# A change to a kernel

A Trainium2 kernel in raw Bass. Each change is traced through the code before it is run; then its result is given, and at the end why.

## The inputs

From the reference program:

~~~python
D_MODEL = 1024
BATCH = 1
SEQ = 512
DEPTH = 2
CONF_WIDTH = 512
CONF_KERNEL = 31
SC_WIDTH = 512
SC_KERNEL = 3
MLA_HEADS = 8
QK_NOPE = 64
QK_ROPE = 32
V_HEAD = 64
Q_LORA = 384
KV_LORA = 256
MLA_WIDTH = MLA_HEADS * V_HEAD
ROPE_THETA = 10000.0
Q_BLOCK = 128
N_BRANCH = 3
LN_EPS = 1e-5
RMS_EPS = 1e-6
DEEPNORM_ALPHA = (2 * DEPTH) ** 0.25
DEEPNORM_BETA = (8 * DEPTH) ** -0.25
ADA_SCALE = 0.5
IN_SIZES = (2 * CONF_WIDTH, CONF_WIDTH, 3 * SC_WIDTH, SC_WIDTH, Q_LORA, KV_LORA, QK_ROPE, MLA_WIDTH, N_BRANCH * D_MODEL)
D_IN = 2 * CONF_WIDTH + CONF_WIDTH + 3 * SC_WIDTH + SC_WIDTH + Q_LORA + KV_LORA + QK_ROPE + MLA_WIDTH + N_BRANCH * D_MODEL
CTX_LEN = 256
GRID_W = 64
N_MIXERS = 2
EXPAND = 2
D_INNER = EXPAND * D_MODEL
MLSTM_HEADS = 4
MLSTM_HEAD_DIM = D_INNER // MLSTM_HEADS
CHUNK = 64
CONV_K = 3
FOURIER_GROUPS = 8
FOURIER_GROUP_DIM = D_INNER // FOURIER_GROUPS
N_MLSTM_LAYERS = (DEPTH + 1) // 2
N_FOURIER_LAYERS = DEPTH // 2
EPS = 1e-6
H = MLSTM_HEADS
def setup_inputs(seed=0):
    out = dict(first_inputs(seed))
    for name, value in second_inputs(seed + 1).items():
        if name != "x":
            out[name + "_2"] = value
    return out
def setup_inputs(seed=0):
    import zlib
    import numpy as np
    out = dict(_drawn_inputs(seed))
    spreads = {}
    factors = {'b_ada': 8.0,
     'conv_a_w': 2.808,
     'conv_a_b': 8.0,
     'ln_a_g': 8.0,
     'ln_a_b': 8.0,
     'q_norm_g': 8.0,
     'kv_norm_g': 8.0,
     'w_uq': 8.0,
     'w_ukv': 4.372,
     'w_c_out': 4.558,
     'm_conv_b_2': 3.446,
     'm_b_i_2': 8.0}
    for name, (base, spread) in spreads.items():
        noise = np.random.default_rng([zlib.crc32(name.encode()), seed]).standard_normal(out[name].shape)
        drawn = base * np.exp(spread * noise) if base else spread * noise
        out[name] = __import__('jax').numpy.asarray(drawn.astype(out[name].dtype))
    for name, factor in factors.items():
        out[name] = (out[name] * factor).astype(out[name].dtype)
    return out
~~~

## The kernel

This version passes the check below. Parts that the changes do not touch are left out, as marked.

~~~python
from contextlib import ExitStack
import numpy as np
import concourse.bass as bass
from concourse import mybir
F32 = mybir.dt.float32
F32R = mybir.dt.float32r
I32 = mybir.dt.int32
ACT = mybir.ActivationFunctionType
ALU = mybir.AluOpType
AX = mybir.AxisListType.X
D = 1024
KT = D // 128
S = 512
L1 = 2
# ... lines 15 to 20 left out
LN_EPS, RMS_EPS = 1e-5, 1e-6
THETA = 10000.0
SM_SCALE = (NOPE + ROPE) ** -0.5
# ... lines 24 to 28 left out
MH = 4
# ... lines 30 to 35 left out
BLK = 1024
POOL_PIECE = 256
RING = 3
# ... lines 39 to 41 left out
ADA_PARTS = 3 * D // S
PER_LAYER = 87
PER_HEAD_A, PER_HEAD_B = 9, 12
BASE_A = L1 * PER_LAYER
# ... lines 46 to 68 left out
        self.n, self.at, self.known = 0, {}, known
# ... lines 70 to 76 left out
        assert label not in self.at, label
        self.at[label] = self.n
    def when(self, *label):
        return self.known[label] if self.known is not None else 1
def program(nc, io, known):
    ctx = ExitStack()
    with ctx:
        base = (nc.sbuf_base + 63) // 64 * 64
        names = [0]
        def at(offset, shape, dtype=F32):
            names[0] += 1
            return nc.alloc_sbuf_tensor_at(f"t{names[0]}_{offset}", list(shape), dtype, offset=base + offset)
        def sem(name):
            return ctx.enter_context(nc.semaphore(name))
        KB = 1024
        R_H, R_U, R_W = 0, 16 * KB, 48 * KB
        R_ADA, R_L, R_B = 84 * KB, 92 * KB, 122 * KB
        R_T, R_Q, R_V, R_C = 138 * KB, 148 * KB, 180 * KB, 196 * KB
        T = 2 * KB
        x = at(R_H, [128, KT, S])
        uH, uL = at(R_U, [128, KT, S], F32R), at(R_U + 16 * KB, [128, KT, S], F32R)
# ... lines 98 to 123 left out
        tmp = [at(R_T + T * i, [128, S]) for i in range(5)]
# ... lines 125 to 127 left out
        sq_t = (tmp[0], tmp[1], tmp[4])
# ... lines 129 to 135 left out
        ident, mask, ones = (at(R_C + T + 512 * i, [128, 128]) for i in range(3))
# ... lines 137 to 142 left out
        ada = at(o_small + 384, [128, 5, 3 * KT])
# ... lines 144 to 149 left out
        o_acc = o_small
        ada_acc = [at(R_ADA + 2 * T + T * k, [128, S]) for k in range(2)]
        ada_turned = at(o_acc, [128, S])
        ada_quarters = at(o_acc + T, [128, 14 * 16])
        fold = at(o_acc + T + 896, [128, 128])
        o_small += 2 * T
        assert base + o_small <= nc.sbuf_usable_end, o_small
        banks = [ctx.enter_context(nc.psum_tensor(f"bank{i}", [128, 512], F32)) for i in range(8)]
        x_park = nc.dram_tensor("x_park", [KT, 128, S], F32, kind="Internal").ap()
        pe_done, act_done, dve_done = sem("pe_done"), sem("act_done"), sem("dve_done")
# ... lines 160 to 162 left out
        shift_landed, scale_landed = ([[sem(f"{n}_landed{g}{half}") for half in range(2)] for g in range(4)] for n in ("shift", "scale"))
# ... lines 164 to 166 left out
        x_landed = [sem(f"x_landed{i}") for i in range(KT)]
        x_parked, x_front_back, x_back, out_stored = sem("x_parked"), sem("x_front_back"), sem("x_back"), sem("out_stored")
        cH2, cL2 = at(84 * KB, [128, KT, CTX], F32R), at(92 * KB, [128, KT, CTX], F32R)
# ... lines 170 to 176 stand in the diff
        xm_f = [at((166 + 3 * i) * KB, [128, SEQ]) for i in range(2)]
        gate_v = [at(172 * KB + 256 * i, [128, NC, 16]) for i in range(2)]
        gate_zero = at(172 * KB + 512, [32, 128])
# ... lines 180 to 198 left out
        g_G = at(o_acc, [128, SEQ])
# ... lines 200 to 241 left out
        PIECES = ((0, CTX), (CTX, CTX + S // 2), (CTX + S // 2, SEQ))
# ... lines 243 to 247 left out
        A_ORDER = [("gates", 0), *(("x", 0, c) for c in range(NC))]
# ... lines 249 to 258 left out
        AB = {key: BASE_A + i for i, key in enumerate(A_ORDER)}
# ... lines 260 to 271 left out
        FB = {key: BASE_F + i for i, key in enumerate(F_ORDER)}
# ... lines 273 to 280 left out
        W_BANK = (0, 1, 6, 7)
        def O_BANK(h): return 0 if h else 1
        def Z_BANK(h): return 1 if h else 0
# ... lines 284 to 290 stand in the diff
        def V(name, l=0, j=0, n=1):
            return vec[:, VEC[name, l] + j:VEC[name, l] + j + n]
        block = ctx.enter_context(nc.Block())
# ... lines 294 to 326 left out
        def _(sp):
            def first_block(b):
                sp.dma_start(raw_of(b)[:], io["blocks"][b]).then_inc(own_landed if b in own_raw else raw_landed[b % RING], 16)
            def first_shift(g, half):
                tiles = io["w_ada"][8 * (g // 2) + 4 * half:8 * (g // 2) + 4 * half + 4].rearrange("t p c -> p t c")
                sp.dma_start(ada_first[g][SHIFT][half][:], tiles[:, :, W_ADA * (g % 2):W_ADA * (g % 2 + 1)]).then_inc(shift_landed[g][half], 16)
            def first_x(j):
                sp.dma_start(x[:, j, :], io["x"][j]).then_inc(x_landed[j], 16)
            def first_scale(g, half):
                tiles = io["w_ada"][16 + 8 * (g // 2) + 4 * half:16 + 8 * (g // 2) + 4 * half + 4].rearrange("t p c -> p t c")
                sp.dma_start(ada_first[g][SCALE][half][:], tiles[:, :, W_ADA * (g % 2):W_ADA * (g % 2 + 1)]).then_inc(scale_landed[g][half], 16)
# ... lines 338 to 375 left out
            for l in range(L1):
                first, last = PER_LAYER * l, PER_LAYER * (l + 1)
# ... lines 378 to 393 left out
            for n, key in enumerate(F_ORDER):
# ... lines 395 to 398 left out
                else:
                    first, cols = B_FU(key[1]), slice(BLK // 2 * key[2], BLK // 2 * (key[2] + 1))
# ... lines 401 to 405 left out
        def _(pool):
# ... lines 407 to 420 left out
            def key_rope_low(b):
                pool.wait_ge(weights_hi, b + 1)
                high, raw = (w[:].rearrange("p (t c) -> p t c", c=128) for w in (hi_of(b), raw_of(b)))
                for t in (0, KT // 2):
                    tiles = slice(t, t + KT // 2)
# ... lines 426 to 436 left out
            first = B_UKV(0) // RING
            for l in range(L1):
# ... lines 439 to 450 left out
                first = B_UKV(l) // RING + 1
# ... lines 452 to 468 left out
        def _(act):
            split = [0]
            def split_to(n):
                while split[0] < min(n, NBLOCKS):
                    b = split[0]
                    if b in own_raw:
                        act.wait_ge(own_landed, 16)
                    elif b in FOLDED:
                        act.wait_ge(dve_done, Dn("folded", *FOLDED[b]))
                    elif b % RING == 0 and b:
                        act.wait_ge(raw_landed[0], 16 * (b // RING))
                    else:
                        act.wait_ge(raw_landed[b % RING], 16 * (b // RING + 1))
                    if b - RING in GATE_BLOCKS:
                        act.wait_ge(dve_done, Dn("gate_w", GATE_BLOCKS[b - RING]))
                    elif b >= 2 * RING:
                        act.wait_ge(pe_done, P("block", b - (2 * RING if b < 3 * RING else RING)))
                    if b in UKV_BLOCKS:
                        act.activation(w_hi[b % RING][:].rearrange("p (t h c) -> p t h c", t=2, h=HEADS),
                                       by_head(w_raw[b % RING]).rearrange("p h t c -> p t h c"), ACT.Copy).then_inc(weights_hi, 1)
                    else:
                        act.activation(hi_of(b)[:], raw_of(b)[:], ACT.Copy).then_inc(weights_hi, 1)
                    split[0] += 1
            def first_scale(half):
                tiles = io["w_ada"][16 + 4 * half:16 + 4 * half + 4].rearrange("t p c -> p t c")
# ... lines 494 to 514 left out
            def layer_out(l, j):
                act.wait_ge(dve_done, Dn(l, "x_norm", j))
                act.activation(x[:, j, :], x[:, j, :], ACT.Identity, bias=V("ln_b", l, j)).then_inc(act_done, a(l, "y", j))
# ... lines 518 to 529 left out
                    act.activation(tmp[j % n][:, 0:cols], tiles[:, j, :], ACT.Square).then_inc(act_done, a(*label, "sq", j))
# ... lines 531 to 536 left out
            def norm_std(cols, n, label, tmp=tmp, bank=3):
                act.wait_ge(pe_done, P(*label, "sq", n - 1))
                if cols == S:
                    cols = S // 4
                act.activation(tmp[2][:, 0:cols], banks[bank][:, 0:cols], ACT.Sqrt, bias=eps_rms[:], scale=1.0 / (128 * n))\
                    .then_inc(act_done, a(*label, "std"))
# ... lines 543 to 546 left out
            for l in range(L1):
# ... lines 548 to 615 left out
                def exp_unit():
# ... lines 617 to 625 left out
                    act.activation(prob[:, u % 2, 0:n], banks[3 + u % 2][:, 0:n], ACT.Exp, bias=nb[:, u % 2:u % 2 + 1],
                                   scale=SM_SCALE, accum_out=rs[:, u % 4:u % 4 + 1]).then_inc(act_done, a(l, "exp", u))
# ... lines 628 to 693 left out
                for j in range(NA):
                    def mid(j=j):
# ... lines 696 to 700 left out
                        act.activation(tmp[0][:], banks[j % 2][:], ACT.Tanh, scale=0.5).then_inc(act_done, a(l, "ag", j))
                        split_to(B_AG(l) + j + 1 + RING)
                    units(24 + j, mid)
                for j in range(NA):
                    def mid(j=j):
                        act.wait_ge(pe_done, P(l, "cg", j))
                        act.wait_ge(dve_done, Dn(l, "csilu", j - 1) if j else Dn(l, "ag", NA - 1))
                        act.activation(tmp[0][:], banks[j % 2][:], ACT.Tanh, scale=0.5).then_inc(act_done, a(l, "cg", j))
# ... lines 709 to 713 left out
                def c_high(j):
# ... lines 715 to 717 left out
                    act.activation(cH[:, j, :], c_silu[:, j, :], ACT.Copy, scale=0.5).then_inc(act_done, a(l, "cH", j))
# ... lines 719 to 729 left out
                for j in range(NA):
                    act.wait_ge(dve_done, Dn(l, "a_cent", j))
                    act.activation(a_sq_t[j], a_acc[:, j, :], ACT.Square).then_inc(act_done, a(l, "a_sq", j))
                o_pair(15)
                act.wait_ge(pe_done, P(l, "a_sq", NA - 1))
                act.activation(tmp[2][:, 0:128], banks[3][:, 0:128], ACT.Sqrt, bias=eps_ln[:], scale=1.0 / WA).then_inc(act_done, a(l, "a_std"))
# ... lines 736 to 739 left out
                for j in range(NA):
# ... lines 741 to 746 left out
                    act.activation(tmp[j % 2][:], a_acc[:, j, :], ACT.Tanh, scale=0.5).then_inc(act_done, a(l, "a_tanh", j))
                merge_gate(0, 2)
                for j in range(NA):
                    act.wait_ge(dve_done, Dn(l, "a_out", j))
                    act.activation(aH[:, j, :], a_acc[:, j, :], ACT.Copy, scale=0.25).then_inc(act_done, a(l, "aH", j))
# ... lines 752 to 757 left out
                for q in range(4):
# ... lines 759 to 764 left out
                    for n in range(6):
                        act.wait_ge(pe_done, P(l, "yb", 2 * q + n // 3, n % 3))
                        split_to(B_Y(l) + 9 * q + 6 + (n + 1) // 2 + RING)
                        if n >= 4:
# ... lines 769 to 771 left out
                            act.activation(mH[:, j, :], sig[3 * c][:], ACT.Copy, scale=0.5).then_inc(act_done, a(l, "mH", j))
                for j in range(KT):
# ... lines 774 to 779 left out
                    if l < L1 - 1:
# ... lines 781 to 787 left out
                    if j == 4:
                        norm_std(CTX, KT, ("nc",), ctx_tmp, 4)
                    if j in (5, 6):
                        for i in CONTEXT_PART[j]:
                            norm_high(cH2, i, CTX, ada[:, 3, i:i + 1], ("nc",), ctx_tmp)
                if l < L1 - 1:
                    root_ahead()
                for j in range(KT):
                    act.wait_ge(dve_done, Dn(l, "x_cent", j))
                    if j >= 3:
                        act.wait_ge(pe_done, P(l, "x_sq", j - 3))
                    act.activation(sq_t[j % 3][:], x[:, j, :], ACT.Square).then_inc(act_done, a(l, "x_sq", j))
                if l == L1 - 1:
                    for i in CONTEXT_PART[7]:
# ... lines 802 to 818 stand in the diff
                act.wait_ge(pe_done, P("xm", h, c))
                if n >= 2:
                    act.wait_ge(xm_parked[c % 2], 16 * (n // 2))
# ... lines 822 to 831 left out
                split_to(AB["x", h, c] + 1 + RING)
            def pads(h, c):
                n, b = NC * h + c, xm_f[c % 2]
                act.wait_ge(dve_done, Dn("conv", *divmod(n - 2, NC)) if n >= 2 else Dn("frames"))
# ... lines 836 to 838 left out
            def first_taps(c):
                acc, w = c_acc[c % 2], lambda k: V("m_conv_w", 0, 9 * c + k)
# ... lines 841 to 844 left out
                act.activation(acc[:, 0:CTX], line_pad[c % 2][:, 0:CTX], ACT.Identity, bias=V("m_conv_b", 0, c), scale=w(3)).then_inc(act_done, a())
                act.activation(acc[:, CTX:].rearrange("p (r w) -> p r w", w=GW), grid_pad[c % 2][:, 0:GR, 0:GW], ACT.Identity,
                               bias=V("m_conv_b", 0, c), scale=w(0)).then_inc(act_done, a("first_taps", c))
# ... lines 848 to 856 left out
            def last_input():
                def tanh(n):
                    lo, hi = PIECES[n]
                    act.activation(c_sig[:, lo:hi], c_acc[1][:, lo:hi], ACT.Tanh).then_inc(act_done, a("last_tanh", n))
                def high(n):
                    lo, hi = PIECES[n]
                    act.wait_ge(dve_done, Dn("last", n))
                    act.activation(xcH[:, 3, lo:hi], c_acc[1][:, lo:hi], ACT.Copy).then_inc(act_done, a("last_high", n))
# ... lines 865 to 999 left out
            for h in range(MH):
# ... lines 1001 to 1006 left out
                def weights_dir(i):
# ... lines 1008 to 1010 left out
                    for k in range(2):
                        bias = m_cols[:, i, k, 4 * k + h:4 * k + h + 1]
# ... lines 1013 to 1207 left out
        def _(dve):
            def wd(*label):
                dve.wait_ge(dve_done, Dn(*label) if label else cd.n)
            def wa(*label):
                dve.wait_ge(act_done, A(*label))
            def wp(*label):
                dve.wait_ge(pe_done, P(*label))
# ... lines 1215 to 1235 left out
            def ada_folded(row, bias, first, n, slot):
                for m in range(4):
                    part, at = slice(32 * m, 32 * (m + 1)), 16 * slot
                    dve.tensor_tensor(ada[part, row, first:first + n], banks[7][part, at + m:at + 4 * n:4],
                                      V("b_ada", bias, first, n)[part, :], ALU.add).then_inc(dve_done, d())
# ... lines 1241 to 1269 left out
            def scaled_vectors():
                for l in range(L1):
                    for name, n in (("conv_a_w", NA * TAPS_A), ("conv_b_w", NA * TAPS_B)):
                        dve.tensor_scalar(V(name, l, 0, n), V(name, l, 0, n), 0.5, None, ALU.mult).then_inc(dve_done, d())
                for name, n, by in (("m_conv_w", 16 * 9, 0.5), ("m_conv_b", 16, 0.5), ("m_skip", 16, 2.0)):
                    dve.tensor_scalar(V(name, 0, 0, n), V(name, 0, 0, n), by, None, ALU.mult).then_inc(dve_done, d())
# ... lines 1276 to 1294 left out
            def first_out(g):
# ... lines 1296 to 1298 left out
                shift, scale = (banks[7][:, at:at + 64:32] for at in (128, 192))
                dve.tensor_tensor(ada[:, 0, 2 * g:2 * g + 2], shift, V("b_ada", 0, 2 * g, 2), ALU.add).then_inc(dve_done, d())
                dve.tensor_tensor(scale1[:, 0, 2 * g:2 * g + 2], scale, scale1[:, 1, 2 * g:2 * g + 2], ALU.add).then_inc(dve_done, d("first_out", g))
            def first_low(j):
# ... lines 1303 to 1308 left out
                low(uL[:, j, :], tmp[U_TMP[j % 3]][:], uH[:, j, :], 0, "uL", j)
            dve.wait_ge(first_vec_landed, 16)
            dve.tensor_scalar(scale1[:, 1, :], V("b_ada", 0, KT, KT), 1.0, None, ALU.add).then_inc(dve_done, d())
# ... lines 1312 to 1316 left out
            def add_square(label, ring, total, j):
                n = len(ring)
                wa(*label, "sq", j)
                wd()
                dve.tensor_tensor(total[:], ring[0][:] if j == 1 else total[:], ring[j % n][:], ALU.add).then_inc(dve_done, d(*label, "added", j))
            def norm_scales(row, g):
                wd()
                dve.tensor_scalar(scale1[:, 0, :], ada[:, row, KT:2 * KT], 1.0, None, ALU.add).then_inc(dve_done, d())
                wd()
                dve.tensor_tensor(scale1[:, 1, :], scale1[:, 0, :], V("norm_g", 0, KT * g, KT), ALU.mult).then_inc(dve_done, d())
            def norm_recip(cols, label, tmp=tmp):
                wa(*label, "std")
                if cols == S:
                    dve.reciprocal(tmp[2][:, 0:S // 4], tmp[2][:, 0:S // 4]).then_inc(dve_done, d(*label, "rstd"))
                    wp(*label, "spread")
# ... lines 1332 to 1343 stand in the diff
                        wa(*ready(j))
                    dve.scalar_tensor_tensor(tmp[3 + j % 2][:, 0:cols], tiles[:, j, :], scale1[:, 1, j:j + 1],
                                             rstd[:] if rstd else tmp[2][:, 0:cols], ALU.mult, ALU.mult).then_inc(dve_done, d(*label, "scaled", j))
                    if j > js[0]:
# ... lines 1348 to 1354 stand in the diff
                gate = ada[:, l, 2 * KT:3 * KT]
                wd()
                dve.tensor_scalar(gate, gate, 1.0 / ALPHA, None, ALU.mult).then_inc(dve_done, d())
            def input_scales(l):
                wd()
                dve.tensor_scalar(scale1[:, 1, :], ada[:, l, KT:2 * KT], 1.0, None, ALU.add).then_inc(dve_done, d())
                wd()
                dve.tensor_tensor(scale1[:, 0, :], scale1[:, 1, :], V("ln_g", l - 1, 0, KT), ALU.mult).then_inc(dve_done, d())
                wd()
                dve.tensor_tensor(scale1[:, 1, :], scale1[:, 1, :], V("ln_b", l - 1, 0, KT), ALU.mult).then_inc(dve_done, d())
                wd()
                dve.tensor_tensor(scale1[:, 1, :], scale1[:, 1, :], ada[:, l, 0:KT], ALU.add).then_inc(dve_done, d(l, "input_scales"))
            def clear_gates():
# ... lines 1368 to 1375 stand in the diff
                cd.also("frames")
            def spread_gates(h):
                b = AB["gates", h]
                dve.wait_ge(weights_lo, b + 1)
                if h >= 2:
                    wp("gate_k", h - 2, NC - 1)
                wd()
                parts = [w[b % RING][:, 0:12 * 16].bitcast(F32).rearrange("p (t g) -> p t g", g=16) for w in (w_hi, w_lo)]
                for n, v in enumerate(parts):
                    for k in range(2):
                        o = 64 * n + 32 * k
                        dve.tensor_copy(gate_w[h % 2][:, :, o:o + 8], v[:, 0:2 * NC, 8 * k:8 * k + 8]).then_inc(dve_done, d())
                dve.tensor_tensor(gate_v[h % 2][:], parts[0][:, 2 * NC:, :], parts[1][:, 2 * NC:, :], ALU.add).then_inc(dve_done, d())
                cd.also("gate_w", h)
            for l in range(L1):
# ... lines 1391 to 1400 left out
                for j in range(KT + 1 if l else 0):
# ... lines 1402 to 1406 left out
                    if j:
                        wa(l, "uH", j - 1)
                        dve.scalar_tensor_tensor(uL[:, j - 1, :], tmp[U_TMP[(j - 1) % 3]][:], scale1[:, 1, j - 1:j], uH[:, j - 1, :].bitcast(F32),
                                                 ALU.add, ALU.subtract).then_inc(dve_done, d(l, "uL", j - 1))
# ... lines 1411 to 1415 left out
                dve.reciprocal(tmp[2][:, 0:128], tmp[2][:, 0:128]).then_inc(dve_done, d(l, "q", "rstd"))
# ... lines 1417 to 1437 left out
                dve.reciprocal(tmp[0][:], tmp[0][:]).then_inc(dve_done, d())
# ... lines 1439 to 1463 left out
                def max_unit():
# ... lines 1465 to 1473 left out
                    dve.tensor_reduce(mx[:, u % 2:u % 2 + 1], s[:, 0:(i + 1) * 128], AX, ALU.max).then_inc(dve_done, d())
# ... lines 1475 to 1477 left out
                def row_recip(u):
# ... lines 1479 to 1481 left out
                    dve.reciprocal(ri[:, u % 2:u % 2 + 1], rs[:, u % 4:u % 4 + 1]).then_inc(dve_done, d(l, "rsum", u))
# ... lines 1483 to 1570 left out
                dve.reciprocal(tmp[2][:, 0:128], tmp[2][:, 0:128]).then_inc(dve_done, d(l, "a", "rstd"))
# ... lines 1572 to 1613 left out
                if l + 1 < L1:
# ... lines 1615 to 1618 left out
                for j in range(KT):
                    if j == KT // 2:
                        dve.wait_ge(x_back, 16 * (KT // 2) * (l + 1))
                    wp(l, "wo", j)
                    held = x if j < KT // 2 else x_old
                    dve.scalar_tensor_tensor(x[:, j, :], banks[j % 2][:], ada[:, l, 2 * KT + j:2 * KT + j + 1], held[:, j, :], ALU.mult, ALU.add)\
                        .then_inc(dve_done, d(l, "r", j))
                    if 0 < j < KT - 1:
                        wd()
                        dve.tensor_tensor(tmp[3][:], x[:, 0, :] if j == 1 else tmp[3][:], x[:, j, :], ALU.add).then_inc(dve_done, d(l, "r_sum", j))
# ... lines 1629 to 1655 stand in the diff
                acc = c_acc[c % 2]
                grid = acc[:, CTX:].rearrange("p (r w) -> p r w", w=GW)
                line = acc[:, 0:CTX]
                n = NC * h + c
                on_act = h == 0 and c
                if on_act and first == 0:
                    wa("first_taps", c)
                elif n >= 2 and first == 0:
                    dve.wait_ge(xc_low, n - 1 if n < 5 else n - 2)
                    dve.wait_ge(xc_parked[c % 2], 16 * (n // 2))
                if first == 0 and not on_act:
# ... lines 1667 to 1672 left out
                for out, src, k in order[first:last]:
# ... lines 1674 to 1676 left out
                    if opens:
                        dve.tensor_scalar(out, src, w(k), bias, ALU.mult, ALU.add).then_inc(dve_done, d())
# ... lines 1679 to 1686 left out
            def last_piece(n):
                lo, hi = PIECES[n]
# ... lines 1689 to 1691 left out
            def last_low(n):
                lo, hi = PIECES[n]
# ... lines 1694 to 1711 left out
            for h in range(MH):
# ... lines 1713 to 1732 left out
                for e in range(NC):
                    latents, context = KEY_BANK[e % 2]
                    wa("kcH", h, e)
                    for k, (bank, lo, hi) in enumerate(((banks[latents], CTX, SEQ), (banks[context], 0, CTX))):
                        dve.scalar_tensor_tensor(kL[:, e, lo:hi], bank[:, 0:hi - lo], DH ** -0.5, kH[:, e, lo:hi].bitcast(F32),
                                                 ALU.mult, ALU.subtract).then_inc(dve_done, d("kL", h, e, k))
# ... lines 1739 to 1758 left out
            dve.scalar_tensor_tensor(g_lf[0:8, :], g_z[0:8, :], 0.0, g_e[0:8, :], ALU.min, ALU.subtract).then_inc(dve_done, d())
# ... lines 1760 to 1764 left out
            for k in range(2):
                for op, src, dst in ((ALU.add, g_lf, g_F[k]), (ALU.max, None, g_M[k])):
# ... lines 1767 to 1772 left out
                    last = 0.0
                    for s_v, o_v, one in zip(spans(k, src), spans(k, dst), (g_one[0:8, 0:CTX], g_one[0:8, CTX:])):
                        dve.tensor_tensor_scan(o_v, one, s_v, last, ALU.mult, op).then_inc(dve_done, d())
                        wd()
                        last = dst[0:8, CTX - 1:CTX] if k == 0 else dst[0:8, 0:1]
            cd.also("g_G")
            wp("cols")
            cols = banks[4][:, 0:128].rearrange("p (i k r) -> p i k r", i=4, k=4)
# ... lines 1781 to 1925 left out
            def fold_tokens(k):
                y, e, o, shift, n = y32[:, k, :], e_t[:, k, :], d_t[:, k, :], ada[:, 4, k:k + 1], S // 2
# ... lines 1928 to 1940 left out
            def turned_low(k):
                wa("eoH", k)
                cols = slice(128 * k, 128 * (k + 1))
# ... lines 1944 to 2053 left out
        def _(pe):
# ... lines 2055 to 2058 left out
            def w_at(b, s):
                h, lo = hi_of(b), lo_of(b)
# ... lines 2061 to 2090 left out
            def first_chunks(out, b, labels, ready, xh=uH, xl=uL):
                for k in range(KT):
                    pe.wait_ge(dve_done, ready(k))
# ... lines 2094 to 2101 left out
            def first_four(banks, labels):
                def step(k, n):
                    pe.wait_ge(dve_done, Dn(0, "uL", k))
# ... lines 2105 to 2131 left out
            def fold_quarters(l):
                pe.wait_ge(dve_done, Dn("ada_quarters", l))
                n = 16 * (11, 13)[l]
# ... lines 2135 to 2144 stand in the diff
                    row = ident[:, 32 * j:32 * j + 1].to_broadcast([128, 32])
                    for m in range(4):
                        mm = pe.matmul(bank[32 * m:32 * (m + 1), 128 * j:128 * (j + 1)], row, quarters[:, 0:128], start=True, stop=True)
                mm.then_inc(pe_done, p(*label, "spread"))
            def keep_busy(bank, n):
                for _ in range(n):
                    pe.matmul(banks[bank][:], ones[:], vec[:, 0:512], start=True, stop=True)
            def context_tile(c, ks):
                b = AB["x", 0, c]
                pe.wait_ge(weights_lo, b + 1)
                for k in ks:
                    pe.wait_ge(dve_done, Dn("nc", "uL", k))
                    product(banks[2 + c][:, 0:CTX], *w_at(b, k), cH2[:, k, :], cL2[:, k, :], k == 0, k == KT - 1)
            def norm_sums(js, cols, label, tmp=tmp, bank=3):
                for j in js:
                    pe.wait_ge(act_done, A(*label, "sq", j))
                    if tmp is sq_t:
                        sum_quarters(banks[bank], sq_t[j % 3], j == 0, j == KT - 1, (*label, "sq", j))
                        continue
                    tile = tmp[j % 2]
                    pe.matmul(banks[bank][:, 0:cols], ones[:], tile[:, 0:cols], start=(j == 0), stop=(j == KT - 1))\
                        .then_inc(pe_done, p(*label, "sq", j))
            def sums_of_two(label, total, square):
                pe.wait_ge(dve_done, Dn(*label, "added", KT - 2))
                sum_quarters(banks[3], total, True, False, (*label, "sq_first"))
                pe.wait_ge(act_done, A(*label, "sq", KT - 1))
# ... lines 2171 to 2192 left out
            for l in range(L1):
# ... lines 2194 to 2223 left out
                for h in range(1, HEADS):
# ... lines 2225 to 2227 left out
                    tiles = [(B_UQ(l) + (3 * h + k) // 8, (3 * h + k) % 8, qnH[:, k, :], qnL[:, k, :]) for k in range(3)]
# ... lines 2229 to 2351 left out
                merge(0, 1, lambda: spread(banks[3], tmp[2], (l, "a")))
# ... lines 2353 to 2371 left out
                            chunk(banks[2 + n % 5][:], [(b, 4 * half + i, xh[:, i, :], xl[:, i, :]) for i in range(NA)],
                                  (l, "yb", jj, k), (b,) if half else ())
                pe.wait_ge(act_done, A(l, "mg", KT - 1, 2))
# ... lines 2375 to 2380 stand in the diff
                pe.wait_ge(dve_done, Dn(l, "r_sum", KT - 2))
                sum_rows(banks[6], tmp[3][:], 2, 0, (l, "x_mean_first"))
                if l == L1 - 1:
                    context_tile(0, range(3))
# ... lines 2385 to 2395 stand in the diff
                    pe.wait_ge(*f)
                pe.wait_ge(weights_lo, b + 1)
                for n, s in enumerate(slots):
# ... lines 2399 to 2401 left out
                    first, last = n == 0, n == len(slots) - 1
                    product(banks[latents][:], wh, wl, *lat(n), first, last)
                    mm = product(banks[context][:, 0:CTX], wh, wl, *con(n), first, last)
# ... lines 2405 to 2407 left out
            def gate(kt, lat, con, label, free):
                for f in free:
                    pe.wait_ge(*f)
                h, last = label[1], label == ("gate_k", MH - 1, NC - 1)
                w = gate_w[h % 2][:, kt, :]
                for n in range(2):
                    pe.matmul(banks[7][0:GATE_ROWS, :], w, lat[n], start=False, stop=(last and n == 1))
                    mm = pe.matmul(banks[6][0:GATE_ROWS, 0:CTX], w, con[n], start=False, stop=(last and n == 1))
# ... lines 2416 to 2422 stand in the diff
                if h == 0:
                    free = [(act_done, A("xm", 0, 0))] if c == 3 else []
                elif h == 1 and c < 3:
# ... lines 2426 to 2434 left out
                pair(AB["x", h, c], range(KT), lambda k: (uH[:, k, :], uL[:, k, :]), lambda k: (cH2[:, k, :], cL2[:, k, :]),
                     X_BANK(h, c), ("xm", h, c), free, True, middle)
            def gate_x(h, c):
# ... lines 2438 to 2440 left out
                for bank, first, n in ((banks[7], CTX, S // 2), (banks[6], 0, CTX // 2)):
                    for half in range(2):
                        part = xm_f[c % 2][:, first + n * half:first + n * (half + 1)]
# ... lines 2444 to 2455 left out
            def projected(name, h, e, free):
                xcl = lambda k: (xcH[:, k, CTX:], xcL[:, k, CTX:])
# ... lines 2458 to 2473 stand in the diff
                for c in range(2):
                    mm = product(banks[c][:], *w_at(AB["x", 0, c], k), uH[:, k, :], uL[:, k, :], k == 0, k == KT - 1)
                    if k == KT - 1:
                        mm.then_inc(pe_done, p("xm", 0, c))
                        cp.also("block", AB["x", 0, c])
            for c in (2, 3):
                xm(0, c, None if c == 3 else lambda: gates_of_two(0, 0))
            for h in range(MH):
# ... lines 2482 to 2489 left out
                b = AB["q", h, 0]
# ... lines 2491 to 2561 left out
            mm.then_inc(pe_done, p("cols"))
# ... lines 2563 to 2847 left out
def second_blocks(g):
# ... lines 2849 to 2851 left out
    def gates(h):
# ... lines 2853 to 2900 left out
def layout(inputs):
# ... lines 2902 to 2905 left out
    ada = [w.reshape(KT, 128, ADA_PARTS, S).transpose(2, 0, 1, 3) for w in (*g["w_ada"], *g["w_ada_2"])]
    ada = np.concatenate([a.reshape(-1, 128, S) for a in (ada[0], np.stack([ada[1], ada[3]], axis=1), ada[2])])
# ... lines 2908 to 2920 left out
def kernel(**inputs):
# ... lines 2922 to 2924 left out
    def build(known):
        nc = bacc.Bacc("TRN2", target_bir_lowering=False, num_devices=1)
        io = {n: nc.dram_tensor(n, a.shape, mybir.dt.from_np(a.dtype), kind="ExternalInput").ap() for n, a in arrays.items()}
        io["out"] = nc.dram_tensor("out", (KT, 128, S), F32, kind="ExternalOutput").ap()
# ... lines 2929 to 2933 left out
~~~

## The check

Each version is built for the chip and then run in the instruction-level simulator with its race detector on. The run must end, and the outputs must be finite and agree with the reference within bounds. A version can fail by a data race, a semaphore race, a deadlock, NaN or inf, wrong values, a read of memory that it has not written, or a refusal by the build. The simulator fills memory that was never written with NaN and refuses most reads of bytes that still belong to an earlier tile.

## Change 1, to the kernel above

~~~diff
--- before.py
+++ after.py
@@ -170,7 +170,8 @@
         xcH, xcL = at(100 * KB, [128, NC, SEQ], F32R), at(112 * KB, [128, NC, SEQ], F32R)
         ctx_x = at(100 * KB, [128, KT, CTX])
         ctx_tmp = [at((108 + i) * KB, [128, CTX]) for i in range(5)]
-        n0_sq = [*sq_t, *(at((124 + 2 * i) * KB, [128, S]) for i in range(5))]
+        tilt_sum = at(114 * KB, [128, S])
+        ln_sq, ln_tilt, ln_b2, ln_parts = (at(o_acc + 32 * i, [128, KT]) for i in range(4))
         kH, kL = at(124 * KB, [128, NC, SEQ], F32R), at(136 * KB, [128, NC, SEQ], F32R)
         qH, qL = at(148 * KB, [128, NC, S], F32R), at(156 * KB, [128, NC, S], F32R)
         q_ctx = ((at(164 * KB, [128, CTX], F32R)[:], at(165 * KB, [128, CTX], F32R)[:]), (kH[:, NC - 1, 0:CTX], kL[:, NC - 1, 0:CTX]))
@@ -284,7 +285,9 @@
         GQ, GK = 0, NC
         GATE_BLOCKS = {AB["gates", h]: h for h in range(MH)}
         OUT_BANK = (7, 2)
+        SPREAD_BANK = (6, 4)
         CONTEXT_PART = {5: range(4), 6: range(4, 6), 7: range(6, KT)}
+        TILT_AT = {2: range(2), 3: range(2, 4), 4: range(4, 5), 5: range(5, 6), 6: range(6, 7)}
         cp, ca, cd = (Count(known and known[i]) for i in range(3))
         p, a, d = cp.mark, ca.mark, cd.mark
         P, A, Dn = cp.when, ca.when, cd.when
@@ -802,17 +805,15 @@
                         norm_high(cH2, i, CTX, ada[:, 3, i:i + 1], ("nc",), ctx_tmp)
                 act.wait_ge(pe_done, P(l, "x_sq", KT - 1))
                 act.activation(tmp[2][:, 0:128], banks[3 + l][:, 0:128], ACT.Sqrt, bias=eps_x[:], scale=1.0 / D).then_inc(act_done, a(l, "x_std"))
+            act.wait_ge(dve_done, Dn("n0", "sum"))
+            act.activation(tmp[2][:, 128:256], tmp[2][:, 128:256], ACT.Sqrt, bias=ln_parts[:, 1:2], scale=1.0 / D).then_inc(act_done, a("n0", "std"))
+            layer_out(L1 - 1, 0)
+            split_to(AB["gates", 0] + 1 + RING)
+            layer_out(L1 - 1, 1)
             for j in range(KT):
-                act.wait_ge(dve_done, Dn(L1 - 1, "x_norm", j))
-                act.activation(n0_sq[j][:], x[:, j, :], ACT.Square, bias=V("ln_b", L1 - 1, j)).then_inc(act_done, a("n0", "sq", j))
-            norm_std(S, KT, ("n0",), bank=5)
-            split_to(AB["gates", 0] + 1 + RING)
-            for j in range(KT // 2):
-                layer_out(L1 - 1, j)
-            for j in range(KT):
+                if j + 2 < KT:
+                    layer_out(L1 - 1, j + 2)
                 norm_high(uH, j, S, ada[:, 2, j:j + 1], ("n0",))
-                if j + KT // 2 < KT:
-                    layer_out(L1 - 1, j + KT // 2)
             def xm_out(h, c, middle=None):
                 n = NC * h + c
                 b, (latents, context) = xm_f[c % 2], X_BANK(h, c)
@@ -1332,12 +1333,14 @@
                     return
                 dve.reciprocal(tmp[2][:, 0:cols], tmp[2][:, 0:cols]).then_inc(dve_done, d())
                 wd()
-            def norm_parts(tiles, hi, lo, js, cols, shift, label, tmp=tmp, ready=None, rstd=None):
+            def norm_parts(tiles, hi, lo, js, cols, shift, label, tmp=tmp, ready=None, rstd=None, ahead=None):
                 def low_part(j):
                     wa(*label, "uH", j)
                     dve.scalar_tensor_tensor(lo[:, j, :], tmp[3 + j % 2][:, 0:cols], shift(j), hi[:, j, :].bitcast(F32),
                                              ALU.add, ALU.subtract).then_inc(dve_done, d(*label, "uL", j))
                 for j in js:
+                    if ahead:
+                        ahead(j)
                     if j >= 2:
                         wd(*label, "uL", j - 2)
                     if ready:
@@ -1348,7 +1351,7 @@
                         low_part(j - 1)
                 low_part(js[-1])
             def x_norm(l, j):
-                dve.scalar_tensor_tensor(x[:, j, :], x[:, j, :], V("ln_g", l, j), banks[6][:], ALU.mult, ALU.mult).then_inc(dve_done, d(l, "x_norm", j))
+                dve.scalar_tensor_tensor(x[:, j, :], x[:, j, :], V("ln_g", l, j), banks[SPREAD_BANK[l]][:], ALU.mult, ALU.mult).then_inc(dve_done, d(l, "x_norm", j))
             def context_parts(js):
                 norm_parts(ctx_x, cH2, cL2, js, CTX, lambda i: ada[:, 3, i:i + 1], ("nc",), ctx_tmp)
             def gate_over_alpha(l):
@@ -1368,8 +1371,36 @@
                 dve.memset(line_pad[0][:], 0.0).then_inc(dve_done, d())
                 for w in gate_w:
                     dve.memset(w[:].bitcast(F32), 0.0).then_inc(dve_done, d())
+            def ln_weights():
+                g, b = V("ln_g", L1 - 1, 0, KT), V("ln_b", L1 - 1, 0, KT)
+                dve.tensor_tensor(ln_sq[:], g, g, ALU.mult).then_inc(dve_done, d())
+                dve.scalar_tensor_tensor(ln_tilt[:], g, 2.0, b, ALU.mult, ALU.mult).then_inc(dve_done, d())
+                dve.tensor_tensor(ln_b2[:], b, b, ALU.mult).then_inc(dve_done, d())
+                wd()
+                for k, w in enumerate((ln_tilt, ln_b2)):
+                    dve.tensor_reduce(ln_parts[:, k:k + 1], w[:], AX, ALU.add).then_inc(dve_done, d("ln_parts", k))
+            def centre_tilt():
+                wp("ln_sums")
+                dve.tensor_scalar(ln_parts[:, 0:1], banks[5][:, 0:1], 1.0 / D, None, ALU.mult).then_inc(dve_done, d())
+                dve.tensor_scalar(ln_parts[:, 1:2], banks[5][:, 1:2], 1.0 / D, RMS_EPS, ALU.mult, ALU.add).then_inc(dve_done, d())
+                wd()
+                dve.tensor_scalar(ln_tilt[:], ln_tilt[:], ln_parts[:, 0:1], None, ALU.subtract).then_inc(dve_done, d("ln_tilt"))
+                wd()
+            def add_tilt(j):
+                if j == 0:
+                    dve.tensor_scalar(tilt_sum[:], x[:, 0, :], ln_tilt[:, 0:1], None, ALU.mult).then_inc(dve_done, d("tilt", 0))
+                    return
+                wd("tilt", j - 1)
+                dve.scalar_tensor_tensor(tilt_sum[:], x[:, j, :], ln_tilt[:, j:j + 1], tilt_sum[:], ALU.mult, ALU.add).then_inc(dve_done, d("tilt", j))
+            def square_of_norm():
+                r, t = tmp[2][:, 0:128], tmp[2][:, 128:256]
+                wd()
+                dve.tensor_tensor(t, banks[7][:, 0:128], r, ALU.mult).then_inc(dve_done, d())
+                wd()
+                dve.tensor_tensor(t, t, banks[5][:, 0:128], ALU.add).then_inc(dve_done, d())
+                wd()
+                dve.tensor_tensor(t, t, r, ALU.mult).then_inc(dve_done, d("n0", "sum"))
             def frames():
-                dve.memset(gate_zero[:], 0.0).then_inc(dve_done, d("gate_zero"))
                 dve.memset(line_pad[1][:], 0.0).then_inc(dve_done, d())
                 for pad in grid_pad:
                     dve.memset(pad[:], 0.0).then_inc(dve_done, d())
@@ -1629,27 +1660,45 @@
                     if l == L1 - 1 and j == 4:
                         norm_scales(3, 0)
                         norm_recip(CTX, ("nc",), ctx_tmp)
+                    if l == L1 - 1 and j == 0:
+                        ln_weights()
                     if l == L1 - 1 and j == 1:
                         clear_gates()
+                    if l == L1 - 1 and j in TILT_AT:
+                        if j == 2:
+                            centre_tilt()
+                        for i in TILT_AT[j]:
+                            wd(l, "r", i)
+                            add_tilt(i)
                     if l == L1 - 1 and j in (5, 6):
                         context_parts(CONTEXT_PART[j])
                 wp(l, "x_mean")
                 for j in range(KT):
+                    if l == L1 - 1 and j == KT - 1:
+                        wp("tilt")
                     dve.scalar_tensor_tensor(x[:, j, :], banks[6][:], -1.0 / D, x[:, j, :], ALU.mult, ALU.add)\
                         .then_inc(dve_done, d(l, "x_cent", j))
                 if l == L1 - 1:
                     context_parts(CONTEXT_PART[7])
                 wa(l, "x_std")
                 dve.reciprocal(tmp[2][:, 0:128], tmp[2][:, 0:128]).then_inc(dve_done, d(l, "x", "rstd"))
-                if l == L1 - 1:
-                    frames()
-                wp(l, "x", "spread")
-            for j in range(KT):
-                x_norm(L1 - 1, j)
+                if l < L1 - 1:
+                    wp(l, "x", "spread")
+            def norms_ahead(j):
+                if j + 2 < KT:
+                    x_norm(L1 - 1, j + 2)
+            square_of_norm()
+            dve.memset(gate_zero[:], 0.0).then_inc(dve_done, d("gate_zero"))
             norm_scales(2, 0)
+            wa("n0", "std")
+            dve.reciprocal(tmp[2][:, 128:256], tmp[2][:, 128:256]).then_inc(dve_done, d("n0", "rstd"))
+            wp(L1 - 1, "x", "spread")
+            x_norm(L1 - 1, 0)
+            x_norm(L1 - 1, 1)
+            wp("n0", "spread")
+            norm_parts(x, uH, uL, range(KT), S, lambda j: ada[:, 2, j:j + 1], ("n0",), ready=lambda j: (L1 - 1, "y", j), rstd=banks[5], ahead=norms_ahead)
+            frames()
             spread_gates(0)
-            norm_recip(S, ("n0",))
-            norm_parts(x, uH, uL, range(KT), S, lambda j: ada[:, 2, j:j + 1], ("n0",), ready=lambda j: (L1 - 1, "y", j), rstd=banks[5])
             def conv(h, c, first=0, last=12):
                 w = lambda k: V("m_conv_w", 0, 9 * (NC * h + c) + k)
                 bias = V("m_conv_b", 0, NC * h + c)
@@ -2135,10 +2184,11 @@
                 pe.matmul(banks[7][:, 0:n], fold[:], ada_quarters[:, 0:n], start=True, stop=True).then_inc(ada_taken, 1)
             def sum_rows(bank, tile, n, j, label):
                 pe.matmul(bank[:], ones[:], tile, start=(j == 0), stop=(j == n - 1)).then_inc(pe_done, p(*label))
-            def sum_quarters(bank, tile, first, last, label):
+            def sum_quarters(bank, tile, first, last, label, weight=ones[:, 0:32]):
                 for j in range(4):
-                    mm = pe.matmul(bank[32 * j:32 * j + 32, 0:128], ones[:, 0:32], tile[:, 128 * j:128 * (j + 1)], start=first, stop=last)
-                mm.then_inc(pe_done, p(*label))
+                    mm = pe.matmul(bank[32 * j:32 * j + 32, 0:128], weight, tile[:, 128 * j:128 * (j + 1)], start=first, stop=last)
+                if label:
+                    mm.then_inc(pe_done, p(*label))
             def spread(bank, quarters, label):
                 pe.wait_ge(dve_done, Dn(*label, "rstd"))
                 for j in range(4):
@@ -2375,6 +2425,10 @@
                 first_chunks(banks[0:2], B_O(l), [(l, "wo", j) for j in range(2)], lambda k: Dn(l, "mL", k), mH, mL)
                 for j in range(2, KT):
                     pe.wait_ge(dve_done, Dn(l, "r", j - 2))
+                    if l == L1 - 1 and j == 2:
+                        for k in range(2):
+                            pe.wait_ge(dve_done, Dn("ln_parts", k))
+                        pe.matmul(banks[5][:, 0:2], ones[:], ln_parts[:, 0:2], start=True, stop=True).then_inc(pe_done, p("ln_sums"))
                     chunk(banks[j % 2][:], [(B_O(l) + j, k, mH[:, k, :], mL[:, k, :]) for k in range(KT)], (l, "wo", j), (B_O(l) + j,))
                     if l == L1 - 1 and 2 <= j <= 4:
                         norm_sums(range(3 * j - 6, min(3 * j - 3, KT)), CTX, ("nc",), ctx_tmp, 4)
@@ -2385,11 +2439,15 @@
                 pe.wait_ge(dve_done, Dn(l, "r", KT - 1))
                 sum_rows(banks[6], x[:, KT - 1, :], 2, 1, (l, "x_mean"))
                 if l == L1 - 1:
-                    context_tile(0, range(3, 6))
-                    context_tile(1, range(1))
+                    pe.wait_ge(dve_done, Dn("tilt", KT - 2))
+                    sum_quarters(banks[5], tilt_sum, True, False, None)
+                    sum_quarters(banks[5], x[:, KT - 1, :], False, True, ("tilt",), ln_tilt[:, KT - 1:KT].to_broadcast([128, 32]))
+                    context_tile(0, range(3, 4))
                 for j in range(KT):
                     pe.wait_ge(act_done, A(l, "x_sq", j))
-                    sum_quarters(banks[3 + l], sq_t[j % 3], j == 0, j == KT - 1, (l, "x_sq", j))
+                    sum_quarters(banks[3 + l], sq_t[j % 3], j == 0, j == KT - 1, (l, "x_sq", j) if l < L1 - 1 else None)
+                    if l == L1 - 1:
+                        sum_quarters(banks[7], sq_t[j % 3], j == 0, j == KT - 1, (l, "x_sq", j), ln_sq[:, j:j + 1].to_broadcast([128, 32]))
             def pair(b, slots, lat, con, bank_pair, label, free, end, middle=None):
                 latents, context = bank_pair
                 for f in free:
@@ -2416,7 +2474,6 @@
                 mm.then_inc(pe_done, p(*label))
             def start_gates():
                 pe.wait_ge(dve_done, Dn("gate_zero"))
-                pe.wait_ge(dve_done, Dn(L1 - 1, "x_norm", KT - 1))
                 pe.matmul(banks[7][:], gate_zero[:], vec[0:32, 0:512], start=True, stop=False)
                 pe.matmul(banks[6][:, 0:CTX], gate_zero[:], vec[0:32, 0:CTX], start=True, stop=False)
             def xm(h, c, middle=None):
@@ -2458,16 +2515,11 @@
                 xcc = lambda k: (xcH[:, k, 0:CTX], xcL[:, k, 0:CTX])
                 pair(AB[name, h, e // 2], [4 * (e % 2) + k for k in range(NC)], xcl, xcc, QUERY_BANK[e] if name == "q" else KEY_BANK[e % 2],
                      (name, h, e), free, e % 2 == 1)
-            context_tile(1, range(1, 6))
-            spread(banks[6], tmp[2], (L1 - 1, "x"))
-            context_tile(0, range(6, KT))
-            context_tile(1, range(6, KT))
-            for j in range(KT):
-                pe.wait_ge(act_done, A("n0", "sq", j))
-                sum_quarters(banks[5], n0_sq[j], j == 0, j == KT - 1, ("n0", "sq", j))
-            keep_busy(7, 1)
-            spread(banks[5], tmp[2], ("n0",))
-            keep_busy(7, 1)
+            context_tile(0, range(4, 8))
+            spread(banks[4], tmp[2], (L1 - 1, "x"))
+            context_tile(1, range(0, 4))
+            spread(banks[5], tmp[2][:, 128:256], ("n0",))
+            context_tile(1, range(4, KT))
             start_gates()
             for k in range(KT):
                 pe.wait_ge(dve_done, Dn("n0", "uL", k))
~~~

### Trace

1. The diff, hunk by hunk.
- Allocations: `n0_sq` goes. `tilt_sum` appears at 114 KB (2 KB), and four 32-byte tiles at `o_acc`.
- Tables: `SPREAD_BANK = (6, 4)` and `TILT_AT`.
- ACT tail: the eight n0 squares and `norm_std` go. One Sqrt on `tmp[2][:, 128:256]`, `layer_out(0)`, `split_to`, `layer_out(1)`, then a loop of `layer_out(j + 2)` and `norm_high(j)`.
- DVE helpers: `norm_parts` gains `ahead`; `x_norm` reads `SPREAD_BANK`; new `ln_weights`, `centre_tilt`, `add_tilt`, `square_of_norm`; the `gate_zero` memset leaves `frames`.
- DVE wo loop and tail: tilt work at j = 0 and 2 to 6, a wait on "tilt" before the last centring, then a new order in which `frames()` and `spread_gates(0)` follow `norm_parts`.
- PE: `sum_quarters` gains a weight and an optional label; `ln_sums` in bank 5; tilt sums in bank 5; weighted squares in bank 7; spreads in banks 4 and 5; `context_tile` split differently; one wait removed from `start_gates`.

2. Arithmetic. With centred c, r = rstd and y = c·g·r + b, the sum of y² is r²·Σg²c² + r·Σ2gbc + Σb². Bank 7 holds Σg²c². Bank 5 holds Σx·(2gb − mean(2gb)), which equals Σ2gbc. `square_of_norm` forms (Q·r + T)·r. The Sqrt uses scale 1/D and bias `ln_parts[:, 1:2]` = Σb²/D + RMS_EPS. The formula is right.

3. Are the small tiles written before they are read? `ln_weights` runs at j = 0, and PE waits for both "ln_parts" labels before `ln_sums`. `ln_sq` precedes them on DVE with a `wd()` between. `centre_tilt` overwrites `ln_parts` only after `wp("ln_sums")`, and so after the PE read. ACT's bias read follows "n0","sum", which is later still. The last earlier use of `ada_turned` at `o_acc`, and any earlier tensor at 114 KB, stand in left-out lines.

4. Tilt trips. j = 2 adds i = 0, 1; j = 3 adds 2, 3; j = 4, 5, 6 add 4, 5, 6. Each has `wd(l, "r", i)`, with r_i issued in the same or an earlier trip, and `wd("tilt", j - 1)` chains the accumulator. Tile 7 is multiplied on PE after "r",7 and "tilt",6. DVE overwrites `x[:, 7, :]` only after `wp("tilt")`. No race shows here.

5. Banks. Could the `first_mm` of one group clear another's partial sum? Bank 5 holds `ln_sums` (closed and read before "tilt",0), then the tilt group, then the n0 spread; bank 4 takes plain squares and bank 7 weighted ones. The interleaved groups lie in different banks. The Trainium skill's PSUM page says that a `first_mm` clears bits over its bank and the quadrants written, so neither disturbs the other. The unlabelled bank-4 sum precedes the labelled bank-7 one, and the tensor engine page has matmuls complete in program order, so "x_sq" covers both.

6. Operand legality. `ln_sq[:, j:j + 1].to_broadcast([128, 32])` has the form of the `ident` column in `spread`: 128 rows, 32 columns, output quadrants at 0/32/64/96. Each DVE instruction in `square_of_norm` has at most one PSUM input, as the PSUM page requires. The spread into bank 5 waits for "n0","rstd", after DVE has read it. The `start_gates` write to bank 7 waits for "gate_zero", which follows the `wd()` covering DVE's bank-7 read. These close.

7. Order on ACT against DVE. ACT issues: Sqrt, `layer_out(L1 - 1, 0)`, `split_to(AB["gates", 0] + 1 + RING)`, `layer_out(L1 - 1, 1)`, the loop. `A_ORDER` begins with ("gates", 0), so AB["gates", 0] = BASE_A = 2·87 = 174. The bound is 174 + 1 + 3 = 178, so the split must include b = 177. Does b = 177 wait on something that moved?

8. For b = 177, `b - RING` is 174. `GATE_BLOCKS` holds AB["gates", h], so `if b - RING in GATE_BLOCKS: act.wait_ge(dve_done, Dn("gate_w", GATE_BLOCKS[b - RING]))` applies, and ACT waits for "gate_w", 0. Only `spread_gates(0)` marks that label, at its end through `cd.also("gate_w", h)`.

9. Where does DVE now issue `spread_gates(0)`? The old tail had it after `norm_scales(2, 0)` and before `norm_parts`; it needed no later ACT output. The new tail has `norm_parts(..., ready=lambda j: (L1 - 1, "y", j), ...)`, then `frames()`, then `spread_gates(0)`.

10. Running both queues. DVE completes `x_norm` 0 and 1, passes the n0 spread, and enters `norm_parts`. At j = 0 it issues `x_norm` 2, waits for "y",0 (given by `layer_out(0)`, before the split) and issues "scaled",0. At j = 1 it issues `x_norm` 3 and executes `wa(*ready(1))`, a wait for "y",1. That mark belongs to `layer_out(L1 - 1, 1)`, which stands behind `split_to` on ACT.

11. ACT stands in `split_to` at b = 177 waiting for "gate_w",0; DVE stands before `spread_gates(0)` waiting for "y",1. Could a left-out earlier `split_to` have taken 177 already? That trip would carry the same wait, at an earlier place on ACT, and DVE would still need "y",1 (and "y",0) from later ACT work. The cycle remains. Could NBLOCKS cut the loop short? Block 177 is AB["x", 0, 2], one of the blocks that `xm` consumes, so it exists. Could another increment lift `dve_done`? DVE itself is stopped, and the awaited count lies past norm_parts, the frame memsets and the gate copies.

12. The remaining places. PE then stops in the final loop at "n0","uL",0, because `low_part(0)` comes after the blocked "scaled",1. The `layer_out` and `norm_high` interleave alone would run: `layer_out(j + 2)` needs `x_norm` j + 2, issued by `ahead(j)` before DVE's wait of that trip. Only the split's gate wait closes the cycle.

13. Weighing. The arithmetic, banks and new operands hold up in the printed lines; the earlier tenants of 114 KB and `o_acc` are unseen. The circular wait between ACT's split of block 177 and DVE's late `spread_gates(0)` occurs on every schedule. The forecast is a deadlock.

Verdict before the run: it deadlocks (chance of passing: 3 in 100).

### Result

The version deadlocked.

~~~text
DeadlockException: Deadlock detected!
simulate(): machine quiescent with 67 timeline(s) still parked — deadlock:
  core 0 I-1250: parked on SemWait { wait: SyncWait { sync_type: semaphore, id: 103, ant_name: Some("weights_hi"), wait_mode: sem_ge_imm, wait_value: Some(178), wait_reg: None }, receive_overhead_ns: 35 }
  core 0 I-15868: parked on SemWait { wait: SyncWait { sync_type: semaphore, id: 102, ant_name: Some("dve_done"), wait_mode: sem_ge_imm, wait_value: Some(1066), wait_reg: None }, receive_overhead_ns: 29 }
[cut]
~~~

## Trying a fix

Steps 7 to 11 found this fault: "weights_hi" at 178 is the count that block 177's split in `split_to` would give. The "dve_done" wait at 1066 cannot be tied to one label from the printed lines, and the message is cut. The split belongs behind ACT's `norm_high` loop.

~~~diff
--- before.py
+++ after.py
@@ -809,5 +809,4 @@
             act.activation(tmp[2][:, 128:256], tmp[2][:, 128:256], ACT.Sqrt, bias=ln_parts[:, 1:2], scale=1.0 / D).then_inc(act_done, a("n0", "std"))
             layer_out(L1 - 1, 0)
-            split_to(AB["gates", 0] + 1 + RING)
             layer_out(L1 - 1, 1)
             for j in range(KT):
@@ -815,4 +814,5 @@
                     layer_out(L1 - 1, j + 2)
                 norm_high(uH, j, S, ada[:, 2, j:j + 1], ("n0",))
+            split_to(AB["gates", 0] + 1 + RING)
             def xm_out(h, c, middle=None):
                 n = NC * h + c
~~~

ACT now gives every "y" and "uH" mark before it asks for "gate_w", 0, so DVE can finish `norm_parts`, `frames` and `spread_gates(0)`. PE needs block 177 only in `xm(0, 2)`, after its final loop; blocks 175 and 176 were likely split in left-out lines. No count or allocation changes. The remaining risk is a race that the deadlock hid, over the unseen earlier tenants of `o_acc` and 114 KB or the moved frames. Chance of passing: 80 in 100.

The patched version passed the check.

The pass confirms that the cycle of ACT's split and DVE's `spread_gates(0)` was the fault, and that it hid no second one that the check finds; the patched version was not run on a chip. The patch cures the fault. It gives up having block 177 split before the `norm_high` loop. Moving `spread_gates(0)` ahead of `norm_parts` is another possible mend. That blocks 175 and 176 were split earlier was a guess at left-out lines; the pass bears it out, since PE waits for both in `context_tile` before the n0 spread that `norm_parts`, and so ACT's loop, needs.

## Why change 1 failed

The rule comes from the code: each queue waits in program order, so a producer must not stand behind a wait for something that its consumer's queue issues only after waiting for that producer. Before the change `spread_gates(0)` stood ahead of `norm_parts` on DVE and needed no later ACT output, so ACT's split could stand where it did. A chip would hang too (not run); the Trainium skill's page on debugging hangs lists an unsatisfiable set of semaphore waits as a cause.

The trace in hindsight. The forecast was right, and steps 8 to 11, which decided it, hold. Step 3 left the earlier tenants of 114 KB and `o_acc` open, on left-out lines; the patched version keeps those allocations and passed the check, which settles it for the simulator. Step 11's claim about an earlier unseen `split_to` was argued from the wait itself. The patched version agrees with step 12: the interleave of `layer_out` and `norm_high` runs once the split no longer stands inside it.

To carry over. When a change moves a producer later on one queue, find every wait on its mark, including those hidden in a helper such as `split_to`. Check that nothing the producer now stands behind needs output issued after that wait.
